# A change to a kernel

A Trainium2 kernel in raw Bass. Each change is traced through the code before it is run; then its result is given, and at the end why.

## The inputs

From the reference program:

~~~python
D_MODEL = 2048
BATCH = 1
SEQ = 256
DEPTH = 1
EPS = 1e-6
NEG_INF = -1e30
FORCE = 1e9
ROPE_THETA = 500000.0
Q_BLOCK = 128
MLA_HEADS = 16
MLA_NOPE = 128
MLA_ROPE = 64
MLA_QK = MLA_NOPE + MLA_ROPE
MLA_V = 128
MLA_Q_RANK = 512
MLA_KV_RANK = 512
NSA_HEADS = 16
NSA_GROUPS = 4
NSA_HPG = NSA_HEADS // NSA_GROUPS
NSA_DK = 192
NSA_DV = 128
NSA_ROPE = NSA_DK // 4
CMP_LEN = 32
CMP_STRIDE = 16
CMP_HIDDEN_K = 4 * NSA_DK
CMP_HIDDEN_V = 4 * NSA_DV
SLC_LEN = 64
SLC_TOPK = 16
WINDOW = 512
SLC_Q_CHUNK = 32
N_BRANCHES = 2
D_FF = -(-8 * D_MODEL // (3 * 256)) * 256
IN_SIZES = (
    MLA_Q_RANK, MLA_KV_RANK, MLA_ROPE,
    NSA_HEADS * NSA_DK,
    NSA_GROUPS * NSA_DK, NSA_GROUPS * NSA_DV,
    NSA_GROUPS * NSA_DK, NSA_GROUPS * NSA_DV,
    NSA_GROUPS * NSA_DK, NSA_GROUPS * NSA_DV,
    NSA_HEADS * 3,
    N_BRANCHES * D_MODEL,
)
D_IN = sum(IN_SIZES)
kernel_name = "hybrid_mla_nsa_gated_swiglu"
~~~

The reference program's inputs, by name, type and shape:

~~~text
x: float32 [1, 256, 2048]
attn_norm_g: float32 [1, 2048]
w_in: float32 [1, 2048, 12144]
mla_q_lat_g: float32 [1, 512]
mla_kv_lat_g: float32 [1, 512]
mla_w_uq: float32 [1, 512, 3072]
mla_w_uk: float32 [1, 512, 2048]
mla_w_uv: float32 [1, 512, 2048]
mla_q_norm_g: float32 [1, 192]
mla_k_norm_g: float32 [1, 192]
nsa_q_norm_g: float32 [1, 192]
nsa_k_norm_g: float32 [1, 3, 192]
cmp_pe_k: float32 [1, 32, 192]
cmp_pe_v: float32 [1, 32, 128]
cmp_k_w1: float32 [1, 6144, 768]
cmp_k_b1: float32 [1, 768]
cmp_k_w2: float32 [1, 768, 192]
cmp_k_b2: float32 [1, 192]
cmp_v_w1: float32 [1, 4096, 512]
cmp_v_b1: float32 [1, 512]
cmp_v_w2: float32 [1, 512, 128]
cmp_v_b2: float32 [1, 128]
w_proj_mla: float32 [1, 2048, 2048]
w_proj_nsa: float32 [1, 2048, 2048]
w_out: float32 [1, 2048, 2048]
ffn_norm_g: float32 [1, 2048]
w_ffn_gate: float32 [1, 2048, 5632]
w_ffn_up: float32 [1, 2048, 5632]
w_ffn_down: float32 [1, 5632, 2048]
~~~

## The kernel

This version passes the check below. Parts that the changes do not touch are left out, as marked.

~~~python
from contextlib import ExitStack, nullcontext
import concourse.bass as bass
from concourse import mybir
F32 = mybir.dt.float32
F32R = mybir.dt.float32r
BF16 = mybir.dt.bfloat16
ALU = mybir.AluOpType
ACT = mybir.ActivationFunctionType
AXX = mybir.AxisListType.X
P = 128
D = 2048
SEQ = 256
TT = SEQ // P
KD = D // P
EPS = 1e-6
HEADS, GROUPS = 16, 4
HPG = HEADS // GROUPS
DK, DV = 192, 128
RANK = 512
MLA_NOPE, MLA_ROT, NSA_ROT = 128, 64, 48
CMP_LEN, CMP_STRIDE = 32, 16
NCMP = (SEQ - CMP_LEN) // CMP_STRIDE + 1
CROWS = GROUPS * NCMP
HID_K, HID_V = 4 * DK, 4 * DV
HALF = DK // 2
D_FF = -(-8 * D // (3 * 256)) * 256
KF = D_FF // P
N = 512
# ... lines 29 to 36 stand in the diff
O_VC = O_KC + GROUPS * DK
O_KS = O_VC + GROUPS * DV
# ... lines 39 to 41 left out
O_GN = O_VW + GROUPS * DV
O_GM = O_GN + HEADS * 3
# ... lines 44 to 50 stand in the diff
                 weight=None, col=None, lhs=None, chunk=None, m=None, width=None, rows=None, step=0, start=0,
                 first=False, last=False, off=None, w=None, c0=None, c1=None, h=None):
        self.kind, self.kinds, self.bank, self.which, self.tile, self.pair = kind, kinds, bank, which, tile, pair
        self.slot, self.job, self.lo, self.hi, self.h = slot, job, lo, hi, h
        self.weight, self.col, self.lhs, self.chunk, self.m, self.width, self.rows = weight, col, lhs, chunk, m, width, rows
        self.step, self.start, self.first, self.last = step, start, first, last
        self.off, self.w, self.c0, self.c1 = off, w, c0, c1
        self.base, self.per, self.ahead = {}, {}, None
class Phase:
    def __init__(self, steps, times=1):
        self.steps, self.times = steps, times
# ... lines 62 to 80 left out
def count(s, i, kind, more=0):
    n, per = s.base.get(kind, 0) + more, s.per.get(kind, 0)
    return i * per + n if per else n
def wait(eng, sem, value):
    if isinstance(value, int) and value <= 0:
        return
    eng.wait_ge(sem, value)
# ... lines 88 to 94 left out
def weave(units, extras):
    steps = []
    for k, u in enumerate(units):
        steps.append(u)
        steps += extras.get(k, [])
    for k in sorted(extras):
        if k >= len(units):
            steps += extras[k]
# ... lines 103 to 121 stand in the diff
        if 1 <= k <= njobs:
            st.append(Step("turn_probs", ("turn_probs",), which=which, job=k - 1))
    return extras
def merge_extras(*many):
    out = {}
    for e in many:
        for k, v in e.items():
            out.setdefault(k, []).extend(v)
    return out
def schedule():
    phases = [Phase([Step("setup", ("fill",))] +
                    [Step("turn_x", ("fill", "sfill"), pair=c, bank=c % 4) for c in range(KD // 2)])]
    b = tile_units("A", "w_in", O_KC, "x", KD, N, 2) + [done("A", "kv", off=0, w=N)]
    b += tile_units("B", "w_in", O_KC + N, "x", KD, N, 2) + [done("B", "kv", off=N, w=N)]
    b += tile_units("A", "w_in", O_KC + 2 * N, "x", KD, 256, 4) + [done("A", "kv", off=2 * N, w=256)]
    krg = tile_units("B", "kr_gates", 0, "x", KD, MLA_ROT + 3 * HEADS, 8)
    b += krg + [done("B", "krg")]
    cq = tile_units("A", "w_in", 0, "x", KD, N, 2)
    b += weave(cq, {0: [Step("turn_kc", ("fill",), slot=0)], 1: [Step("turn_kc", ("fill",), slot=1)],
                    2: [Step("turn_kc", ("fill",), slot=2), Step("turn_vc", ("fill",), slot=0)],
                    3: [Step("turn_vc", ("fill",), slot=1), Step("flat", ("flat",), which="v")], 4: [Step("turn_kc", ("fill",), slot=3)],
                    5: [Step("flat", ("flat",), which="k0")], 6: [Step("flat", ("flat",), which="k1")]})
# ... lines 144 to 150 stand in the diff
    c += weave(fk, {0: [done("B", "hidden_v")],
                    20: [Step("turn_hidden", ("fill", "sfill"), c0=6, c1=10)]})
    ckv = tile_units("B", "w_in", RANK, "x", KD, N, 2)
    w2v = tile_units("A", "cmp_v_w2", 0, "hv", HID_V // P, DV, 4)
    w2k = tile_units("A", "cmp_k_w2", 0, "hk", HID_K // P, DK, 3)
# ... lines 156 to 163 stand in the diff
    u = tile_units("A", "mla_w_uk", 0, "ckv", 4, N, 2, step=N)
    u += tile_units("B", "mla_w_uq", 0, "cq", 4, 2 * DK, 2, step=4 * DK)
# ... lines 166 to 202 stand in the diff
        u += tile_units("B", "w_proj_nsa", 0, "on", KD, N, 2, step=N, start=0 if not back else N)
        ex = {7: [done("A", "gate_n")], 15: [Step("done_y_n", ("tileB", "merged"), bank="B", tile=back)]}
# ... lines 205 to 211 left out
    for n in range(NT):
        bank = "AB"[n % 2]
        what, t = ("turn_h", n - 1) if n else ("turn_merged", NT - 1)
        ex = {k + 1: [Step(what, ("fill", "sfill"), pair=k, tile=t)] for k in range(2)}
# ... lines 216 to 218 left out
        u = tile_units("A", "w_ffn_gate", 0, "x", KD, N, 2, step=N, start=N if back else 0)
        u += tile_units("B", "w_ffn_up", 0, "x", KD, N, 2, step=N, start=N if back else 0)
        ex = {7: [Step("done_ff_gate", ("tileA", "ff"), bank="A")], 15: [done("B", "ff_up")]}
# ... lines 222 to 232 left out
        bank = "AB"[n % 2]
        u = tile_units(bank, "w_ffn_down", n * N, "ff", KF, N, 2)
        ex = {2: [Step("turn_ff", ("fill", "sfill"), pair=0, tile=FT - 1)], 3: [Step("turn_ff", ("fill", "sfill"), pair=1, tile=FT - 1)]} if n == 0 else {}
# ... lines 236 to 238 left out
def build(nc, A, out):
    PH = schedule()
    with ExitStack() as ctx:
# ... lines 242 to 244 left out
        def at(name, shape, dt, off):
# ... lines 246 to 251 left out
        def sb(name, shape, dt=F32):
            return at(name, shape, dt, base[0])
# ... lines 254 to 256 left out
        xT_hi = sb("xT_hi", [P, KD, SEQ], F32R)
        xT_lo = sb("xT_lo", [P, KD, SEQ], F32R)
# ... lines 259 to 285 stand in the diff
            return at(name, shape, dt, FIXED + int(kb * KB))
        latT = [[over(f"lat{w}_{p}", [P, 4, SEQ], F32R, 4 * (2 * w + k)) for k, p in enumerate(("hi", "lo"))] for w in range(2)]
        x_sb = over("x_sb", [P, TT, D], F32, 16)
# ... lines 289 to 292 left out
        fv = [over(f"fv_{p}", [P, CMP_LEN, CROWS], F32R, 46 + 7.5 * k) for k, p in enumerate(("hi", "lo"))]
        lat = over("lat", [P, TT, 2, RANK], F32, 61)
        kv = over("kv", [P, TT, 1280], F32, 69)
        kc_turned = over("kc_turned", [HALF, GROUPS, 2, SEQ], F32, 79)
# ... lines 297 to 302 stand in the diff
        hT = [over(f"hT_{p}", [P, 10, CROWS], F32R, 84 + 2.5 * k) for k, p in enumerate(("hi", "lo"))]
        kc = over("kc", [CROWS, DK], F32, 89)
# ... lines 305 to 307 left out
        qk_m = over("qk_m", [P, TT, 8, DK], F32, 64)
        qkT_m = over("qkT_m", [HALF, 8, 2 * SEQ], F32, 76)
        v_m = over("v_m", [P, TT, HPG, DV], F32, 92)
        on = [over(f"on_{p}", [P, HEADS, SEQ], F32R, 64 + 16 * k) for k, p in enumerate(("hi", "lo"))]
        qkT_n = over("qkT_n", [HALF, 6, 2 * SEQ], F32, 0)
        v_n = over("v_n", [P, TT, 2, DV], F32, 12)
        qk_n = over("qk_n", [P, TT, 6, DK], F32, 96)
# ... lines 315 to 320 left out
        ps = [ctx.enter_context(nc.psum_tensor(f"ps{b}", [P, 512], F32)) for b in range(8)]
        BANK = {"A": (ps[0], ps[1]), "B": (ps[2], ps[3])}
        S, TP, OP, QT = ps[4], ps[5], ps[6], ps[7]
        rx, hrx, msx = small[:, 0:2], small[:, 2:4], small[:, 4:6]
        ms, rs = small[:, 8:24], small[:, 24:40]
        mhalf = small[:, 40:56]
        mx, nm, sm, rc = small[:, 56:59], small[:, 59:62], small[:, 62:65], small[:, 65:68]
        hss, rh, rh2 = small[:, 72:80], small[:, 80:82], small[:, 82:84]
# ... lines 329 to 334 stand in the diff
        x_in = [sem(f"x_in{q}") for q in range(NT)]
        xt_in = sem("xt_in")
# ... lines 337 to 339 left out
        free = {"A": sem("freeA"), "B": sem("freeB")}
        filled, fill_hi, fill_out = sem("filled"), sem("fill_hi"), sem("fill_out")
        ms_ready, rstd_ready, scaled, roped = sem("ms_ready"), sem("rstd_ready"), sem("scaled"), sem("roped")
# ... lines 343 to 345 left out
        scored, negmax, exped, probs = sem("scored"), sem("negmax"), sem("exped"), sem("probs_ready")
        turned, pt_out, valued, o_hi, o_free = sem("turned"), sem("pt_out"), sem("valued"), sem("o_hi"), sem("o_free")
# ... lines 348 to 430 left out
        def split_hi(act, s, i, more, rows, n):
            k = slot_of(s, more)
            act.wait_ge(loaded[k], load_count(s, i, more))
            wait(act, used, count(s, i, "unit", more + 1 - RING))
            nc.scalar.activation(whi[0:rows, k, 0:n], raw[0:rows, k, 0:n], ACT.Copy).then_inc(hi_made, 1)
        def split_lo(dve, s, i, more, rows, n):
            k = slot_of(s, more)
            wait(dve, hi_made, count(s, i, "unit", more + 1))
            nc.vector.tensor_tensor(wlo[0:rows, k, 0:n], raw[0:rows, k, 0:n], whi[0:rows, k, 0:n].bitcast(F32),
# ... lines 440 to 447 stand in the diff
                (rows_sb[0:KD, :], A["attn_norm_g"].rearrange("(c p) -> c p", p=P)),
                (rows_sb[KD:2 * KD, :], A["ffn_norm_g"].rearrange("(c p) -> c p", p=P)),
# ... lines 450 to 465 left out
            def copy(dst, src, **kw):
                return nc.scalar.activation(dst, src, ACT.Copy, **kw)
# ... lines 468 to 474 left out
            for s, i in walk(act, PH):
# ... lines 476 to 548 left out
                elif k in ("done_nsa_k", "done_nsa_q"):
                    act.wait_ge(used, count(s, i, "unit"))
                    h0 = 4 if k == "done_nsa_k" else s.h
                    for t in range(TT):
                        ins = copy(qk_n[:, t, h0:h0 + 2, :], BANK[s.bank][t][:, 0:2 * DK].rearrange("p (h n) -> p h n", h=2),
                                   scale=rx[:, t:t + 1])
                    ins.then_inc(free[s.bank], 1)
                elif k == "done_nsa_v":
                    act.wait_ge(used, count(s, i, "unit"))
                    for t in range(TT):
                        ins = copy(v_n[:, t, :, :], BANK[s.bank][t][:, 0:2 * DV].rearrange("p (h n) -> p h n", h=2),
                                   scale=rx[:, t:t + 1])
                    ins.then_inc(free[s.bank], 1)
                elif k == "done_gate_m":
# ... lines 563 to 565 left out
                    ins.then_inc(free[s.bank], 1)
                elif k == "done_gate_n":
                    act.wait_ge(used, count(s, i, "unit"))
# ... lines 569 to 586 stand in the diff
                    if s.which == "mla":
                        copy(pT[:, 0:3 * P], TP[:, 0:3 * P]).then_inc(pt_out, 1)
                    else:
                        copy(pT[:, 0:3 * P], TP[:, 0:3 * P])
                        copy(pT[0:CROWS, 3 * P:4 * P], TP[0:CROWS, 3 * P:4 * P]).then_inc(pt_out, 1)
                elif k == "values":
                    if s.last:
# ... lines 594 to 596 left out
                        copy(o[:, bass.ds(i * HPG + r, 1), :].rearrange("p a n -> p (a n)"), OP[:, 0:SEQ]).then_inc(o_hi, 1)
                elif k == "turn_merged":
                    hi = mT[0]
                    c0 = (i * 4 if s.tile is None else s.tile * 4) + 2 * s.pair
# ... lines 601 to 626 left out
            act.wait_ge(stored, 16 * NT)
        @block.vector
        def _(dve):
            def fence():
                nc.vector.drain()
            def turn_split(s, i, src, hi, lo, gain=None):
                wait(dve, fill_hi, count(s, i, "sfill", 1))
                for c in range(src.shape[1]):
                    if gain is None:
                        ins = nc.vector.tensor_tensor(lo[:, c, :], src[:, c, :], hi[:, c, :].bitcast(F32), ALU.subtract)
                    else:
# ... lines 638 to 653 stand in the diff
            first = True
            for s, i in walk(dve, PH):
# ... lines 656 to 663 left out
                elif k == "setup":
                    dve.wait_ge(filled, 1)
# ... lines 666 to 685 left out
                elif k == "flat":
# ... lines 687 to 702 left out
                    if s.which == "v":
                        hi, lo = fv[0][:], fv[1][:]
                    else:
                        hi, lo = fk[0][:, c::2, :], fk[1][:, c::2, :]
                    nc.vector.tensor_tensor(lo, flat[0:n], hi.bitcast(F32), ALU.subtract).then_inc(flat_out, 1)
                elif k == "lat_a":
# ... lines 709 to 718 stand in the diff
                        ins = nc.vector.scalar_tensor_tensor(out=lat[:, t, s.which, :], in0=lat[:, t, s.which, :], scalar=rs[:, t:t + 1],
                                                             in1=g_lat[:, s.which, :], op0=ALU.mult, op1=ALU.mult)
                    ins.then_inc(scaled, 1)
# ... lines 722 to 724 left out
                elif k in ("done_hidden_k", "done_hidden_v"):
                    kk = k[-1]
                    c0, n = (0, HID_K) if kk == "k" else (HID_K, HID_V)
# ... lines 728 to 739 left out
                    nc.vector.tensor_tensor(a, a, x, ALU.mult).then_inc(made["arg_" + kk], 1)
# ... lines 741 to 743 left out
                    nc.vector.tensor_tensor(x, a, x, ALU.mult).then_inc(made["hidden_" + kk], 1)
                    fence()
                elif k == "turn_hidden":
                    n = s.c1 - s.c0
                    wait(dve, fill_hi, count(s, i, "sfill", 1))
                    nc.vector.tensor_tensor(hT[1][:, s.c0:s.c1, :], QT[:, 0:n * CROWS].rearrange("p (c n) -> p c n", c=n),
                                            hT[0][:, s.c0:s.c1, :].bitcast(F32), ALU.subtract).then_inc(fill_out, 1)
                elif k == "done_cmp_k":
# ... lines 752 to 758 stand in the diff
                    nc.vector.tensor_tensor(v_c[:], BANK[s.bank][0][0:CROWS, 0:DV], b2[:, DK:], ALU.add).then_inc(free[s.bank], 1)
                elif k == "cmp_norm":
# ... lines 761 to 764 left out
                    hw = NSA_ROT // 2
                    x1, x2 = kc[:, 0:hw], kc[:, hw:2 * hw]
                    t = [rot[0:CROWS, 2, 32 * q:32 * q + hw] for q in range(4)]
                    for q, (xx, cs) in enumerate(((x1, cos_c), (x2, sin_c), (x2, cos_c), (x1, sin_c))):
                        nc.vector.tensor_tensor(t[q], xx, cs[:], ALU.mult)
# ... lines 770 to 813 stand in the diff
                    n = 2 if s.which == "mla" else 3
# ... lines 815 to 824 left out
                    nc.vector.tensor_scalar(Pb[:, P:3 * P], Pb[:, P:3 * P], rc[:, 1:2], None, ALU.mult).then_inc(probs, 1)
# ... lines 826 to 846 left out
                elif k == "done_y_n":
# ... lines 848 to 853 left out
                    nc.vector.tensor_tensor(mt[:], mt[:], m, ALU.add).then_inc(made["merged"], 1)
                elif k == "turn_merged":
                    c0 = (i * 4 if s.tile is None else s.tile * 4) + 2 * s.pair
                    turn_split(s, i, FB[s.pair][:, :].rearrange("p (c n) -> p c n", c=2), mT[0][:, bass.ds(c0, 2), :], mT[1][:, bass.ds(c0, 2), :])
                elif k == "done_h":
# ... lines 859 to 863 left out
                    ins.then_inc(free[s.bank], 1)
# ... lines 865 to 871 stand in the diff
                               gcols[:, KD + c0:KD + c0 + 2])
                elif k == "h_norm":
                    nc.vector.tensor_reduce(msh, hss.rearrange("p (t n) -> p t n", t=TT), AXX, ALU.add)
                    fence()
                    nc.vector.tensor_scalar(msh, msh, 1.0 / D, EPS, ALU.mult, ALU.add).then_inc(h_ms, 1)
# ... lines 877 to 879 left out
                    nc.vector.tensor_tensor(hs2, rh, rh2, ALU.mult).then_inc(h_rstd, 1)
# ... lines 881 to 883 left out
                        ins = nc.vector.scalar_tensor_tensor(out=ft[:, t, :], in0=ft[:, t, :], scalar=1.0, in1=BANK["A"][t][:, :],
                                                             op0=ALU.add, op1=ALU.mult)
# ... lines 886 to 890 left out
                        ins = nc.vector.scalar_tensor_tensor(out=ft[:, t, :], in0=ft[:, t, :], scalar=hs2[:, t:t + 1], in1=BANK["B"][t][:, :],
                                                             op0=ALU.mult, op1=ALU.mult)
                    ins.then_inc(free["B"], 1)
                elif k == "turn_ff":
                    c0 = (i * 4 if s.tile is None else s.tile * 4) + 2 * s.pair
                    turn_split(s, i, FB[s.pair][:, :].rearrange("p (c n) -> p c n", c=2), fT[0][:, bass.ds(c0, 2), :], fT[1][:, bass.ds(c0, 2), :])
                elif k == "done_down":
# ... lines 898 to 901 left out
                    ins.then_inc(free[s.bank], 1)
        @block.gpsimd
        def _(pool):
            def fence():
# ... lines 906 to 911 stand in the diff
            rsqrt(rx, msx, TT).then_inc(x_rstd, 1)
            pool.wait_ge(const, 16 * (NCONST - NFIRST))
# ... lines 914 to 920 stand in the diff
                    rsqrt(rs[0:CROWS, 0:1], ms[0:CROWS, 0:1], 1, CROWS).then_inc(cmp_rstd, 1)
# ... lines 922 to 948 stand in the diff
                return nc.tensor.transpose(dst, src, ident[0:rows, 0:rows])
# ... lines 950 to 954 left out
            for s, i in walk(pe, PH):
                k = s.kind
                if k in PAIRED:
                    pe.wait_ge(fill_out, count(s, i, "fill", -1))
                elif "fill" in s.kinds and k not in ("setup", "turn_x"):
                    pe.wait_ge(fill_out, count(s, i, "fill"))
# ... lines 961 to 994 left out
                elif k == "turn_x":
                    pe.wait_ge(x_in[s.pair // 2], 16)
                    pe.wait_ge(fill_out, max(1, count(s, i, "fill") - 3))
                    turn_pair(x_sb, 2 * s.pair * P, FB[s.bank]).then_inc(filled, 1)
                elif k == "turn_kc":
                    pe.wait_ge(free["A"], 2)
                    pe.wait_ge(free["B"], 1)
# ... lines 1002 to 1005 left out
                    ins.then_inc(filled, 1)
# ... lines 1007 to 1013 stand in the diff
                    for c in range(s.c0, s.c1):
                        ins = turn(QT[:, (c - s.c0) * CROWS:(c - s.c0 + 1) * CROWS], hid[:, c * P:(c + 1) * P], CROWS)
                    ins.then_inc(filled, 1)
                elif k == "turn_cmp":
                    pe.wait_ge(cmp_normed, 1)
# ... lines 1019 to 1035 stand in the diff
                    mm(S[:, 0:P], identb[:], maskb[:], start=True, stop=False)
                    mm(S[:, 2 * P:3 * P], identb[:], maskb[:], start=False, stop=False)
# ... lines 1038 to 1046 left out
                        ins = mm(S[:, P:3 * P], q[1], T[:, kk, c * SEQ:(c + 1) * SEQ], start=False, stop=c == 1)
                    ins.then_inc(scored, 1)
# ... lines 1049 to 1054 stand in the diff
                        ins = turn(TP[0:CROWS, 3 * P:4 * P], Pb[:, 3 * P:3 * P + CROWS])
                    ins.then_inc(turned, 1)
                elif k == "values":
                    pe.wait_ge(pt_out, count(s, i, "values", 1))
# ... lines 1059 to 1062 left out
                    if start:
                        pe.wait_ge(o_free, count(s, i, "head", 1))
# ... lines 1065 to 1076 left out
                    pe.wait_ge(free["AB"[s.tile % 2]], count(s, i, "tile" + "AB"[s.tile % 2]))
                    turn_pair(h, s.tile * N + 2 * s.pair * P, FB[s.pair]).then_inc(filled, 1)
                elif k == "turn_ff":
                    pe.wait_ge(free["B"], count(s, i, "tileB"))
# ... lines 1081 to 1122 left out
~~~

## The check

Each version is built for the chip and then run in the instruction-level simulator with its race detector on. The run must end, and the outputs must be finite and agree with the reference within bounds. A version can fail by a data race, a semaphore race, a deadlock, NaN or inf, wrong values, a read of memory that it has not written, or a refusal by the build. The simulator fills memory that was never written with NaN and refuses most reads of bytes that still belong to an earlier tile.

## Change 1, to the kernel above

~~~diff
--- before.py
+++ after.py
@@ -29,8 +29,8 @@
 NT = D // N
 FT = D_FF // N
 SCALE = DK ** -0.5
-MASKED = -1e30
-FLOOR = 1e28
+MASKED = -1e34
+LOWEST = -1e26
 O_KR = 2 * RANK
 O_Q = O_KR + MLA_ROT
 O_KC = O_Q + HEADS * DK
@@ -44,7 +44,7 @@
 D_IN = O_GM + 2 * D
 RING = 4
 SLOT = 1024
-AHEAD = 2
+AHEAD = 3
 NCONST, NFIRST = 22, 5
 class Step:
     def __init__(self, kind, kinds=(), bank=None, which=None, tile=None, pair=None, slot=None, job=None, lo=None, hi=None,
@@ -103,19 +103,24 @@
     return steps
 def done(bank, what, **about):
     return Step("done_" + what, ("tile" + bank,), bank=bank, **about)
-def piece(which, lo, hi, part):
-    kinds = {"a": ("norm_a",), "b": ("norm_b", "rope")}[part]
-    return Step("norm_" + part, kinds, which=which, lo=lo, hi=hi)
-def turn_head(which, slot):
-    return Step("turn_head", ("fill",), which=which, slot=slot)
-def jobs(which, njobs, at):
+def k_sq(which):
+    return Step("k_sq", ("ms",) + ("rope",) * (which == "mla"), which=which)
+def k_scale(which):
+    return Step("k_scale", ("scale",) + ("rope",) * (which == "nsa"), which=which)
+def q_sq(which, h):
+    return Step("q_sq", ("ms", "rope"), which=which, h=h)
+def turn_heads(which, a, b, before=0):
+    return Step("turn_heads", ("fill", "fill"), which=which, lo=a, hi=b, job=before)
+def jobs(which, njobs, at, turns):
     extras = {}
     for k in range(njobs + 2):
         st = extras.setdefault(at[k], [])
         if 1 <= k <= njobs:
             st.append(Step("probs", ("probs",), which=which, job=k - 1))
+        if k in turns:
+            st.insert(0, turn_heads(which, *turns[k], max(0, k - 1)))
         if k < njobs:
-            st.append(Step("scores", ("scores",), which=which, job=k))
+            st.append(Step("scores", ("scores",), which=which, job=k, lo=2 if k in turns else 0))
         if k >= 2:
             last = which == "mla" or (k - 2) % 2 == 1
             st.append(Step("values", ("values",) + ("head",) * last, which=which, job=k - 2, last=last))
@@ -144,7 +149,7 @@
     b += [done("A", "lat", which=0)]
     phases.append(Phase(b))
     fv = tile_units("B", "cmp_v_w1", 0, "fv", CMP_LEN, HID_V, 2)
-    c = weave(fv, {2: [Step("lat_a", ("norm_a",), which=0)], 5: [Step("lat_b", ("norm_b",), which=0)],
+    c = weave(fv, {1: [Step("gains")], 2: [Step("lat_a", ("ms",), which=0)], 5: [Step("lat_b", ("scale",), which=0)],
                    8: [Step("turn_lat", ("fill", "sfill"), which=0, pair=0)], 10: [Step("turn_lat", ("fill", "sfill"), which=0, pair=1)],
                    12: [Step("load_b")]})
     fk = tile_units("A", "cmp_k_w1", 0, "fk", CMP_LEN * 2, HID_K, 1, rows=HALF)
@@ -156,8 +161,8 @@
     c += weave(ckv, {0: [done("A", "hidden_k")], 1: w2v + [done("A", "cmp_v")],
                      4: [Step("turn_hidden", ("fill", "sfill"), c0=0, c1=4)], 5: [Step("turn_hidden", ("fill", "sfill"), c0=4, c1=6)],
                      6: w2k + [done("A", "cmp_k")],
-                     7: [done("B", "lat", which=1), Step("cmp_norm", ("cmp_norm",)), Step("lat_a", ("norm_a",), which=1),
-                         Step("lat_b", ("norm_b",), which=1),
+                     7: [done("B", "lat", which=1), Step("cmp_norm", ("cmp_norm",)), Step("lat_a", ("ms",), which=1),
+                         Step("lat_b", ("scale",), which=1),
                          Step("turn_lat", ("fill", "sfill"), which=1, pair=0), Step("turn_lat", ("fill", "sfill"), which=1, pair=1),
                          Step("turn_cmp", ("fill",))]})
     phases.append(Phase(c))
@@ -166,37 +171,28 @@
     u += tile_units("A", "mla_w_uq", 2 * DK, "cq", 4, 2 * DK, 2, step=4 * DK)
     u += tile_units("B", "mla_w_uv", 0, "ckv", 4, N, 2, step=N)
     u += tile_units("A", "w_in", O_GM, "x", KD, N, 2, step=N)
-    ex = {1: [done("A", "mla_k")],
-          2: [piece("mla", 4, 8, "a")],
-          3: [done("B", "mla_q", h=0)],
-          4: [piece("mla", 4, 8, "b")],
-          5: [done("A", "mla_q", h=2), piece("mla", 0, 2, "a")],
-          7: [done("B", "mla_v"), piece("mla", 0, 2, "b"), piece("mla", 2, 4, "a")],
-          8: [turn_head("mla", 4), piece("mla", 2, 4, "b")],
-          9: [turn_head("mla", 0), turn_head("mla", 5)],
-          10: [turn_head("mla", 1)],
-          11: [turn_head("mla", 6), turn_head("mla", 2)],
-          12: [turn_head("mla", 7)], 13: [turn_head("mla", 3)],
-          16: [done("A", "gate_m")]}
-    phases.append(Phase(weave(u, merge_extras(ex, jobs("mla", HPG, [10, 11, 12, 13, 14, 15]))), GROUPS))
+    ex = {1: [done("A", "mla_k"), k_sq("mla")],
+          2: [k_scale("mla")],
+          3: [done("B", "mla_q", h=0), q_sq("mla", 0)],
+          5: [done("A", "mla_q", h=2), q_sq("mla", 2)],
+          7: [done("B", "mla_v"), turn_heads("mla", HPG, 0)],
+          15: [done("A", "gate_m")]}
+    jb = jobs("mla", HPG, [8, 9, 10, 11, 13, 15], {k: (HPG + k + 1, k + 1) for k in range(HPG - 1)})
+    phases.append(Phase(weave(u, merge_extras(ex, jb)), GROUPS))
     u = tile_units("A", "ks_kw", 0, "x", KD, 2 * DK, 2, step=DK)
     u += tile_units("B", "vs_vw", 0, "x", KD, 2 * DV, 4, step=DV)
     u += tile_units("A", "w_in", O_Q, "x", KD, 2 * DK, 2, step=4 * DK)
     u += tile_units("B", "w_in", O_Q + 2 * DK, "x", KD, 2 * DK, 2, step=4 * DK)
     u += tile_units("A", "w_proj_mla", 0, "om", KD, N, 2, step=N)
-    ex = {7: [done("A", "nsa_k")],
-          8: [piece("nsa", 4, 6, "a")],
-          10: [piece("nsa", 4, 6, "b")],
+    ex = {7: [done("A", "nsa_k"), k_sq("nsa")],
+          9: [k_scale("nsa")],
           11: [done("B", "nsa_v")],
-          16: [turn_head("nsa", 4)], 17: [turn_head("nsa", 5)],
-          19: [done("A", "nsa_q", h=0), piece("nsa", 0, 2, "a")],
-          21: [piece("nsa", 0, 2, "b")],
-          25: [turn_head("nsa", 0)], 26: [turn_head("nsa", 1)],
-          27: [done("B", "nsa_q", h=2), piece("nsa", 2, 4, "a")],
-          28: [piece("nsa", 2, 4, "b")],
-          30: [turn_head("nsa", 2)], 31: [turn_head("nsa", 3)],
-          40: [done("A", "y_m")]}
-    jb = jobs("nsa", 2 * HPG, [27, 28, 29, 30, 31, 32, 33, 34, 35, 35])
+          14: [turn_heads("nsa", 4, 5)],
+          19: [done("A", "nsa_q", h=0), q_sq("nsa", 0)],
+          22: [turn_heads("nsa", 0, 1)],
+          27: [done("B", "nsa_q", h=2), q_sq("nsa", 2)],
+          35: [done("A", "y_m")]}
+    jb = jobs("nsa", 2 * HPG, [23, 24, 26, 28, 30, 31, 32, 33, 34, 35], {4: (2, 3)})
     phases.append(Phase(weave(u, merge_extras(ex, jb)), GROUPS))
     def merged(back):
         u = tile_units("A", "w_in", O_GM + D, "x", KD, N, 2, step=N, start=0 if not back else N)
@@ -259,27 +255,25 @@
         PB_OFF = base[0]
         Pbs = sb("probs", [P, 2, N])
         pT = sb("pT", [P, N])
-        rot = sb("rot", [P, 4, 256])
+        rot = sb("rot", [P, 4, 128])
         ident = sb("ident", [P, P])
         identb = sb("identb", [P, P], BF16)
         maskb = sb("maskb", [P, P], BF16)
         cmaskb = sb("cmaskb", [P, TT, GROUPS, CROWS], BF16)
-        cos_m = sb("cos_m", [P, TT, MLA_ROT // 2])
-        sin_m = sb("sin_m", [P, TT, MLA_ROT // 2])
         cos_n = sb("cos_n", [P, TT, NSA_ROT // 2])
         sin_n = sb("sin_n", [P, TT, NSA_ROT // 2])
         cos_c = sb("cos_c", [CROWS, NSA_ROT // 2])
         sin_c = sb("sin_c", [CROWS, NSA_ROT // 2])
         g_head = sb("g_head", [P, 6, DK])
         gcols = sb("gcols", [P, 2 * KD])
-        peT_k = sb("peT_k", [HALF, 2, CMP_LEN])
-        peT_v = sb("peT_v", [P, CMP_LEN])
         kr = sb("kr", [P, TT, MLA_ROT])
         gates = sb("gates", [P, HEADS, 2, 3])
         kcT = sb("kcT_cmp", [HALF, 2, CROWS])
         v_c = sb("v_c", [CROWS, DV])
-        junk = sb("junk", [P, DK])
-        small = sb("small", [P, 192])
+        junk = sb("junk", [P, 4, DK])
+        rot_m = sb("rot_m", [P, 4, TT, MLA_ROT // 2])
+        rot_n = sb("rot_n", [P, 4, TT, NSA_ROT // 2])
+        small = sb("small", [P, 208])
         FIXED = base[0]
         KB = 1024
         def over(name, shape, dt, kb):
@@ -297,6 +291,10 @@
         vc_turned = over("vc_turned", [P, GROUPS, SEQ], F32, 87)
         flat = over("flat", [P, CMP_LEN, CROWS], F32, 91)
         g_lat = over("g_lat", [P, 2, RANK], F32, 98.5)
+        cos_m = over("cos_m", [P, TT, MLA_ROT // 2], F32, 102.5)
+        sin_m = over("sin_m", [P, TT, MLA_ROT // 2], F32, 102.75)
+        peT_k = over("peT_k", [HALF, 2, CMP_LEN], F32, 103)
+        peT_v = over("peT_v", [P, CMP_LEN], F32, 103.25)
         hid = over("hid", [CROWS, HID_K + HID_V], F32, 69)
         hid_a = over("hid_a", [CROWS, HID_K + HID_V], F32, 74)
         b1 = over("b1", [CROWS, HID_K + HID_V], F32, 79)
@@ -329,6 +327,9 @@
         gsig = small[:, 88:88 + 96]
         msh = small[:, 84:86]
         hs2 = small[:, 86:88]
+        ms_q, rq = ms[:, 8:16], rs[:, 8:16]
+        neg_rq = small[:, 184:200].rearrange("p (r n) -> p r n", n=4)
+        ms_kr = small[:, 200:202]
         const = sem("const")
         const0 = sem("const0")
         bias_in = sem("bias_in")
@@ -440,8 +441,19 @@
                                     ALU.subtract).then_inc(split, 1)
         FB = [QT, TP, S, OP]
         PAIRED = ("turn_merged", "turn_h", "turn_ff")
+        def bank_of_queries(s):
+            return "AB"[(s.h == 0) == (s.which == "mla")]
         def head_view(which):
-            return (qk_m, qkT_m, cos_m, sin_m, MLA_NOPE, MLA_ROT // 2) if which == "mla" else (qk_n, qkT_n, cos_n, sin_n, 0, NSA_ROT // 2)
+            return (qk_m, qkT_m, rot_m, MLA_NOPE, MLA_ROT // 2) if which == "mla" else (qk_n, qkT_n, rot_n, 0, NSA_ROT // 2)
+        def query(s):
+            return s.job if s.which == "mla" else s.job // 2
+        def branches(s):
+            b = [(0, P, 0), (P, 3 * P, 1)]
+            return b + [(3 * P, 3 * P + CROWS, s.job % 2)] if s.which == "nsa" else b
+        def order(s):
+            if s.which == "mla":
+                return (0, 1)
+            return (1, 2, 0) if s.job % 2 else (0, 1, 2)
         @block.scalar
         def _(act):
             consts = (
@@ -569,18 +581,17 @@
                     for t in range(TT):
                         ins = nc.scalar.activation(mt[:, t, :], BANK[s.bank][t][:, :], ACT.Tanh, scale=hrx[:, t:t + 1])
                     ins.then_inc(free[s.bank], 1)
-                elif k == "turn_head":
-                    if s.slot % 2 == 0:
-                        wait(act, filled, count(s, i, "fill", 1))
-                        copy(head_view(s.which)[1][:, s.slot, :], QT[0:HALF, :]).then_inc(fill_out, 1)
+                elif k == "turn_heads":
+                    act.wait_ge(filled, count(s, i, "fill", 1))
+                    copy(head_view(s.which)[1][:, s.lo, :], QT[0:HALF, :]).then_inc(fill_out, 1)
                 elif k == "scores":
                     Pb = Pbs[:, s.job % 2, :]
                     act.wait_ge(negmax, count(s, i, "scores", 1))
-                    nc.scalar.activation(Pb[:, 0:P], S[:, 0:P], ACT.Exp, bias=nm[:, 0:1], scale=SCALE, accum_out=sm[:, 0:1])
-                    ins = nc.scalar.activation(Pb[:, P:3 * P], S[:, P:3 * P], ACT.Exp, bias=nm[:, 1:2], scale=SCALE, accum_out=sm[:, 1:2])
-                    if s.which == "nsa":
-                        ins = nc.scalar.activation(Pb[:, 3 * P:3 * P + CROWS], S[:, 3 * P:3 * P + CROWS], ACT.Exp, bias=nm[:, 2:3],
-                                                   scale=SCALE, accum_out=sm[:, 2:3])
+                    for n, (c0, c1, tile) in enumerate(branches(s)):
+                        m = 2 * query(s) + tile
+                        o = order(s)[n]
+                        ins = nc.scalar.activation(Pb[:, c0:c1], S[:, c0:c1], ACT.Exp, bias=nm[:, o:o + 1], scale=rq[:, m:m + 1],
+                                                   accum_out=sm[:, n:n + 1])
                     ins.then_inc(exped, 1)
                 elif k == "turn_probs":
                     act.wait_ge(turned, count(s, i, "turn_probs", 1))
@@ -638,16 +649,17 @@
                         ins = nc.vector.scalar_tensor_tensor(out=lo[:, c, :], in0=src[:, c, :], scalar=gain[:, c:c + 1],
                                                              in1=hi[:, c, :].bitcast(F32), op0=ALU.mult, op1=ALU.subtract)
                 ins.then_inc(fill_out, 1)
-            def square_sum(x, acc, j=None):
-                j = junk[0:x.shape[0], 0:x.shape[1]] if j is None else j
-                nc.vector.tensor_tensor_reduce(j, x, x, 1.0, 0.0, ALU.mult, ALU.add, acc)
-                fence()
-            nc.vector.memset(junk[:, 0:8], 0.0).then_inc(o_free, 1)
+            def square_sum(x, acc, j):
+                wide = not isinstance(j, int)
+                nc.vector.tensor_tensor_reduce(j if wide else junk[0:x.shape[0], j, 0:x.shape[1]], x, x, 1.0, 0.0, ALU.mult, ALU.add, acc)
+                if wide:
+                    fence()
+            nc.vector.memset(junk[:, 0, 0:8], 0.0).then_inc(o_free, 1)
             fence()
             for q in range(NT):
                 dve.wait_ge(x_in[q], 16)
                 for t in range(TT):
-                    square_sum(x_sb[:, t, q * N:(q + 1) * N], hss[:, t * NT + q:t * NT + q + 1], rot[:, 0:2, :].rearrange("p a n -> p (a n)"))
+                    square_sum(x_sb[:, t, q * N:(q + 1) * N], hss[:, t * NT + q:t * NT + q + 1], rot[:].rearrange("p a n -> p (a n)"))
             nc.vector.tensor_reduce(msx, hss.rearrange("p (t n) -> p t n", t=TT), AXX, ALU.add)
             fence()
             nc.vector.tensor_scalar(msx, msx, 1.0 / D, EPS, ALU.mult, ALU.add).then_inc(ms_x, 1)
@@ -709,10 +721,10 @@
                     b = "AB"[s.which]
                     dve.wait_ge(free[b], count(s, i, "tile" + b))
                     for t in range(TT):
-                        square_sum(lat[:, t, s.which, :], ms[:, t:t + 1], rot[:, 0:2, :].rearrange("p a n -> p (a n)"))
+                        square_sum(lat[:, t, s.which, :], ms[:, t:t + 1], rot[:].rearrange("p a n -> p (a n)"))
                     nc.vector.tensor_scalar(ms[:, 0:2], ms[:, 0:2], 1.0 / RANK, EPS, ALU.mult, ALU.add).then_inc(ms_ready, 1)
                 elif k == "lat_b":
-                    dve.wait_ge(rstd_ready, count(s, i, "norm_a"))
+                    dve.wait_ge(rstd_ready, count(s, i, "ms"))
                     if s.which == 0:
                         dve.wait_ge(const, 16 * (NCONST - NFIRST))
                     for t in range(TT):
@@ -752,7 +764,8 @@
                     dve.wait_ge(used, count(s, i, "unit"))
                     nc.vector.tensor_tensor(kc[:], BANK[s.bank][0][0:CROWS, 0:DK], b2[:, 0:DK], ALU.add).then_inc(free[s.bank], 1)
                     fence()
-                    square_sum(kc[:], ms[0:CROWS, 0:1])
+                    square_sum(kc[:], ms[0:CROWS, 0:1], 0)
+                    fence()
                     nc.vector.tensor_scalar(ms[0:CROWS, 0:1], ms[0:CROWS, 0:1], 1.0 / DK, EPS, ALU.mult, ALU.add).then_inc(made["cmp_k"], 1)
                 elif k == "done_cmp_v":
                     dve.wait_ge(used, count(s, i, "unit"))
@@ -770,44 +783,84 @@
                     fence()
                     nc.vector.tensor_tensor(x1, t[0], t[1], ALU.subtract)
                     nc.vector.tensor_tensor(x2, t[2], t[3], ALU.add).then_inc(cmp_normed, 1)
-                elif k == "norm_a":
+                    fence()
+                elif k == "gains":
+                    dve.wait_ge(const, 16 * (NCONST - NFIRST))
+                    def with_query(kg, qg, rotated, plain):
+                        nc.vector.scalar_tensor_tensor(out=g_head[:, kg, plain], in0=g_head[:, kg, plain], scalar=SCALE, in1=g_head[:, qg, plain],
+                                                       op0=ALU.mult, op1=ALU.mult)
+                        nc.vector.tensor_scalar(g_head[:, kg, rotated], g_head[:, kg, rotated], SCALE, None, ALU.mult)
+                    def rotation(table, cos, sin, g, start, hw):
+                        for n, (cs, g0) in enumerate(((cos, start), (sin, start + hw), (cos, start + hw), (sin, start))):
+                            nc.vector.tensor_tensor(table[:, n, :, :], cs[:], g_head[:, g, g0:g0 + hw].unsqueeze(1).to_broadcast([P, TT, hw]), ALU.mult)
+                    with_query(1, 0, slice(MLA_NOPE, DK), slice(0, MLA_NOPE))
+                    for kg in (3, 4, 5):
+                        with_query(kg, 2, slice(0, NSA_ROT), slice(NSA_ROT, DK))
+                    rotation(rot_m, cos_m, sin_m, 0, MLA_NOPE, MLA_ROT // 2)
+                    rotation(rot_n, cos_n, sin_n, 2, 0, NSA_ROT // 2)
+                    fence()
+                    hw = MLA_ROT // 2
+                    for t in range(TT):
+                        square_sum(kr[:, t, :], ms_kr[:, t:t + 1], t)
+                    fence()
+                    nc.vector.tensor_tensor(kr[:], kr[:], g_head[:, 1, MLA_NOPE:DK].unsqueeze(1).to_broadcast([P, TT, MLA_ROT]), ALU.mult)
+                    fence()
+                    x1, x2 = kr[:, :, 0:hw], kr[:, :, hw:2 * hw]
+                    q4 = [junk[:, q, 0:TT * hw].rearrange("p (t n) -> p t n", t=TT) for q in range(4)]
+                    for q, (xx, cs) in enumerate(((x1, cos_m), (x2, sin_m), (x2, cos_m), (x1, sin_m))):
+                        nc.vector.tensor_tensor(q4[q], xx, cs[:], ALU.mult)
+                    fence()
+                    nc.vector.tensor_tensor(x1, q4[0], q4[1], ALU.subtract)
+                    nc.vector.tensor_tensor(x2, q4[2], q4[3], ALU.add)
+                    fence()
+                elif k == "k_sq":
                     X = head_view(s.which)[0]
                     dve.wait_ge(free["A"], count(s, i, "tileA"))
-                    dve.wait_ge(free["B"], count(s, i, "tileB"))
-                    if s.which == "mla" and s.lo == HPG:
+                    n, w = (HPG, MLA_NOPE) if s.which == "mla" else (2, DK)
+                    for t in range(TT):
+                        for q in range(n):
+                            square_sum(X[:, t, 4 + q, 0:w], ms[:, t * n + q:t * n + q + 1], (t * n + q) % 4)
+                        if n == 4 or t == 1:
+                            fence()
+                    if s.which == "mla":
                         for t in range(TT):
-                            nc.vector.tensor_copy(X[:, t, HPG:2 * HPG, MLA_NOPE:DK], kr[:, t, :].unsqueeze(1).to_broadcast([P, HPG, MLA_ROT]))
+                            nc.vector.tensor_scalar(ms[:, t * n:t * n + n], ms[:, t * n:t * n + n], ms_kr[:, t:t + 1], None, ALU.add)
                         fence()
-                    n = s.hi - s.lo
+                    nc.vector.tensor_scalar(ms[:, 0:TT * n], ms[:, 0:TT * n], 1.0 / DK, EPS, ALU.mult, ALU.add).then_inc(ms_ready, 1)
+                elif k == "k_scale":
+                    X = head_view(s.which)[0]
+                    n, w = (HPG, MLA_NOPE) if s.which == "mla" else (2, DK)
+                    dve.wait_ge(rstd_ready, count(s, i, "ms"))
                     for t in range(TT):
                         for q in range(n):
-                            square_sum(X[:, t, s.lo + q, :], ms[:, t * n + q:t * n + q + 1])
-                    nc.vector.tensor_scalar(ms[:, 0:TT * n], ms[:, 0:TT * n], 1.0 / DK, EPS, ALU.mult, ALU.add).then_inc(ms_ready, 1)
-                elif k == "norm_b":
-                    X = head_view(s.which)[0]
-                    n = s.hi - s.lo
-                    dve.wait_ge(rstd_ready, count(s, i, "norm_a"))
-                    for t in range(TT):
-                        for q in range(n):
-                            g = {"mla": 0 if s.lo < 4 else 1, "nsa": 2 if s.lo < 4 else 4 + q}[s.which]
-                            x = X[:, t, s.lo + q, :]
-                            ins = nc.vector.scalar_tensor_tensor(out=x, in0=x, scalar=rs[:, t * n + q:t * n + q + 1], in1=g_head[:, g, :],
+                            x = X[:, t, 4 + q, 0:w]
+                            ins = nc.vector.scalar_tensor_tensor(out=x, in0=x, scalar=rs[:, t * n + q:t * n + q + 1],
+                                                                 in1=g_head[:, 1 if s.which == "mla" else 4 + q, 0:w],
                                                                  op0=ALU.mult, op1=ALU.mult)
                     ins.then_inc(scaled, 1)
-                elif k == "turn_head":
-                    if s.slot % 2 == 1:
-                        wait(dve, filled, count(s, i, "fill", 1))
-                        nc.vector.tensor_copy(head_view(s.which)[1][:, s.slot, :], QT[0:HALF, :]).then_inc(fill_out, 1)
+                elif k == "q_sq":
+                    X = head_view(s.which)[0]
+                    b = bank_of_queries(s)
+                    dve.wait_ge(free[b], count(s, i, "tile" + b))
+                    m = ms_q[:, 2 * s.h:2 * s.h + 4]
+                    for q in range(2):
+                        for t in range(TT):
+                            square_sum(X[:, t, s.h + q, :], m[:, 2 * q + t:2 * q + t + 1], 2 * q + t)
+                    fence()
+                    nc.vector.tensor_scalar(m, m, 1.0 / DK, EPS, ALU.mult, ALU.add).then_inc(ms_ready, 1)
+                elif k == "turn_heads":
+                    dve.wait_ge(filled, count(s, i, "fill", 2))
+                    nc.vector.tensor_copy(head_view(s.which)[1][:, s.hi, :], TP[0:HALF, :]).then_inc(fill_out, 1)
                 elif k == "scores":
                     dve.wait_ge(scored, count(s, i, "scores", 1))
-                    nc.vector.tensor_reduce(mx[:, 0:1], S[:, 0:P], AXX, ALU.max)
-                    nc.vector.tensor_reduce(mx[:, 1:2], S[:, P:3 * P], AXX, ALU.max)
-                    n = 2
-                    if s.which == "nsa":
-                        nc.vector.tensor_reduce(mx[:, 2:3], S[:, 3 * P:3 * P + CROWS], AXX, ALU.max)
-                        n = 3
-                    fence()
-                    nc.vector.tensor_scalar(nm[:, 0:n], mx[:, 0:n], -SCALE, FLOOR, ALU.mult, ALU.min).then_inc(negmax, 1)
+                    dve.wait_ge(rstd_ready, count(s, i, "ms"))
+                    br = branches(s)
+                    for (c0, c1, _), o in zip(br, order(s)):
+                        nc.vector.tensor_reduce(mx[:, o:o + 1], S[:, c0:c1], AXX, ALU.max)
+                    fence()
+                    r, start = query(s), s.job % 2 if s.which == "nsa" else 0
+                    nc.vector.scalar_tensor_tensor(out=nm[:, 0:len(br)], in0=mx[:, 0:len(br)], scalar=LOWEST,
+                                                   in1=neg_rq[:, r, start:start + len(br)], op0=ALU.max, op1=ALU.mult).then_inc(negmax, 1)
                 elif k == "probs":
                     Pb = Pbs[:, s.job % 2, :]
                     dve.wait_ge(exped, count(s, i, "probs", 1))
@@ -865,7 +918,7 @@
                     fence()
                     for t in range(TT):
                         square_sum(h[:, t, s.tile * N:(s.tile + 1) * N], hss[:, t * NT + s.tile:t * NT + s.tile + 1],
-                                   rot[:, 0:2, :].rearrange("p a n -> p (a n)"))
+                                   rot[:].rearrange("p a n -> p (a n)"))
                 elif k == "turn_h":
                     c0 = s.tile * 4 + 2 * s.pair
                     turn_split(s, i, FB[s.pair][:, :].rearrange("p (c n) -> p c n", c=2), xT_hi[:, c0:c0 + 2, :], xT_lo[:, c0:c0 + 2, :],
@@ -906,6 +959,18 @@
                 nc.gpsimd.drain()
             def rsqrt(dst, src, n, rows=P):
                 return nc.gpsimd.tensor_tensor(dst, src, mhalf[0:rows, 0:n], ALU.pow)
+            def rotate(X, h0, start, hw, tables, before):
+                x1 = X[:, :, h0:h0 + 2, start:start + hw]
+                x2 = X[:, :, h0:h0 + 2, start + hw:start + 2 * hw]
+                t = [rot[:, q, 0:TT * 2 * hw].rearrange("p (t n h) -> p t n h", t=TT, n=2) for q in range(4)]
+                for q, x in enumerate((x1, x2, x2, x1)):
+                    nc.gpsimd.tensor_tensor(t[q], x, tables[q].unsqueeze(2).to_broadcast([P, TT, 2, hw]), ALU.mult)
+                fence()
+                if before:
+                    before()
+                nc.gpsimd.tensor_tensor(x1, t[0], t[1], ALU.subtract)
+                nc.gpsimd.tensor_tensor(x2, t[2], t[3], ALU.add).then_inc(roped, 1)
+                fence()
             nc.gpsimd.memset(mhalf, -0.5)
             fence()
             pool.wait_ge(ms_x, 1)
@@ -914,7 +979,7 @@
             for s, i in walk(pool, PH):
                 k = s.kind
                 if k == "lat_a":
-                    pool.wait_ge(ms_ready, count(s, i, "norm_a", 1))
+                    pool.wait_ge(ms_ready, count(s, i, "ms", 1))
                     rsqrt(rs[:, 0:TT], ms[:, 0:TT], TT).then_inc(rstd_ready, 1)
                 elif k == "done_cmp_k":
                     pool.wait_ge(made["cmp_k"], 1)
@@ -922,27 +987,32 @@
                 elif k == "h_norm":
                     pool.wait_ge(h_ms, 1)
                     rsqrt(rh, msh, TT).then_inc(h_pow, 1)
-                elif k == "norm_a":
-                    n = TT * (s.hi - s.lo)
-                    pool.wait_ge(ms_ready, count(s, i, "norm_a", 1))
+                elif k == "k_sq":
+                    n = TT * (HPG if s.which == "mla" else 2)
+                    pool.wait_ge(ms_ready, count(s, i, "ms", 1))
                     rsqrt(rs[:, 0:n], ms[:, 0:n], n).then_inc(rstd_ready, 1)
-                elif k == "norm_b":
-                    X, _, cos, sin, start, hw = head_view(s.which)
-                    n = s.hi - s.lo
-                    pool.wait_ge(scaled, count(s, i, "norm_b", 1))
-                    x1 = X[:, :, s.lo:s.hi, start:start + hw]
-                    x2 = X[:, :, s.lo:s.hi, start + hw:start + 2 * hw]
-                    c = cos[:].unsqueeze(2).to_broadcast([P, TT, n, hw])
-                    sn = sin[:].unsqueeze(2).to_broadcast([P, TT, n, hw])
-                    t = [rot[:, q, 0:TT * n * hw].rearrange("p (t n h) -> p t n h", t=TT, n=n) for q in range(4)]
-                    nc.gpsimd.tensor_tensor(t[0], x1, c, ALU.mult)
-                    nc.gpsimd.tensor_tensor(t[1], x2, sn, ALU.mult)
-                    nc.gpsimd.tensor_tensor(t[2], x2, c, ALU.mult)
-                    nc.gpsimd.tensor_tensor(t[3], x1, sn, ALU.mult)
-                    fence()
-                    nc.gpsimd.tensor_tensor(x1, t[0], t[1], ALU.subtract)
-                    nc.gpsimd.tensor_tensor(x2, t[2], t[3], ALU.add).then_inc(roped, 1)
-                    fence()
+                    if s.which == "mla":
+                        fence()
+                        for t in range(TT):
+                            ins = nc.gpsimd.tensor_tensor(qk_m[:, t, HPG:2 * HPG, MLA_NOPE:DK],
+                                                          kr[:, t, :].unsqueeze(1).to_broadcast([P, HPG, MLA_ROT]),
+                                                          rs[:, t * HPG:(t + 1) * HPG].unsqueeze(2).to_broadcast([P, HPG, MLA_ROT]), ALU.mult)
+                        ins.then_inc(roped, 1)
+                elif k == "k_scale" and s.which == "nsa":
+                    pool.wait_ge(scaled, count(s, i, "scale", 1))
+                    rotate(qk_n, 4, 0, NSA_ROT // 2, (cos_n[:], sin_n[:], cos_n[:], sin_n[:]), None)
+                elif k == "q_sq":
+                    X, _, tables, start, hw = head_view(s.which)
+                    b = bank_of_queries(s)
+                    pool.wait_ge(free[b], count(s, i, "tile" + b))
+                    rotate(X, s.h, start, hw, [tables[:, n] for n in range(4)], lambda: pool.wait_ge(ms_ready, count(s, i, "ms", 1)))
+                    q = slice(2 * s.h, 2 * s.h + 4)
+                    rsqrt(rq[:, q], ms_q[:, q], 4)
+                    fence()
+                    r = rq[:, q].rearrange("p (r n) -> p r n", n=2)
+                    for c in (0, 2):
+                        ins = nc.gpsimd.tensor_scalar(neg_rq[:, s.h:s.h + 2, c:c + 2], r, -1.0, None, ALU.mult)
+                    ins.then_inc(rstd_ready, 1)
         @block.tensor
         def _(pe):
             def turn(dst, src, rows=P):
@@ -1007,7 +1077,7 @@
                 elif k == "turn_vc":
                     turn_pair(kv, GROUPS * DK + 2 * s.slot * P, QT).then_inc(filled, 1)
                 elif k == "turn_lat":
-                    pe.wait_ge(scaled, count(s, i, "norm_b"))
+                    pe.wait_ge(scaled, count(s, i, "scale"))
                     turn_pair(lat[:, :, s.which, :], 2 * s.pair * P, QT).then_inc(filled, 1)
                 elif k == "turn_hidden":
                     pe.wait_ge(made["hidden_" + ("k" if s.c0 < 6 else "v")], 1)
@@ -1019,17 +1089,21 @@
                     for c in range(2):
                         ins = turn(QT[0:HALF, c * CROWS:(c + 1) * CROWS], kc[:, c * HALF:(c + 1) * HALF], CROWS)
                     ins.then_inc(filled, 1)
-                elif k == "turn_head":
+                elif k == "turn_heads":
                     X = head_view(s.which)[0]
                     pe.wait_ge(roped, count(s, i, "rope"))
-                    for c in range(2):
-                        for t in range(TT):
-                            ins = turn(QT[0:HALF, c * SEQ + t * P:c * SEQ + (t + 1) * P], X[:, t, s.slot, c * HALF:(c + 1) * HALF])
-                    ins.then_inc(filled, 1)
+                    pe.wait_ge(scaled, count(s, i, "scale"))
+                    if s.job:
+                        pe.wait_ge(pt_out, count(s, i, "turn_probs"))
+                    for slot, bank in ((s.lo, QT), (s.hi, TP)):
+                        for c in range(2):
+                            for t in range(TT):
+                                ins = turn(bank[0:HALF, c * SEQ + t * P:c * SEQ + (t + 1) * P], X[:, t, slot, c * HALF:(c + 1) * HALF])
+                        ins.then_inc(filled, 1)
                 elif k == "scores":
                     T = head_view(s.which)[1]
                     r, kk = (s.job, HPG + s.job) if s.which == "mla" else (s.job // 2, HPG + s.job % 2)
-                    pe.wait_ge(fill_out, count(s, i, "fill"))
+                    pe.wait_ge(fill_out, count(s, i, "fill", -s.lo))
                     wait(pe, exped, count(s, i, "scores"))
                     def mm(dst, l, rr, **kw):
                         return nc.tensor.matmul(dst, l, rr, skip_group_check=True, **kw)
@@ -1049,6 +1123,7 @@
                 elif k == "turn_probs":
                     Pb = Pbs[:, s.job % 2, :]
                     pe.wait_ge(probs, count(s, i, "turn_probs", 1))
+                    pe.wait_ge(fill_out, count(s, i, "fill"))
                     for q in range(3):
                         ins = turn(TP[:, q * P:(q + 1) * P], Pb[:, q * P:(q + 1) * P])
                     if s.which == "nsa":
~~~

### Trace

1. Hunks in order.
 - Constants: `MASKED` -1e34, `LOWEST` -1e26 replaces `FLOOR`; `AHEAD` 2 to 3 with `RING` 4.
 - Step makers: `k_sq`, `k_scale`, `q_sq`, `turn_heads` (two fills) replace `piece` and `turn_head`; `jobs` takes `turns`.
 - Schedule: `gains` added; MLA and NSA weaves rewritten.
 - SBUF: `rot` halved, `junk` grown, `rot_m`, `rot_n` new; `cos_m`, `sin_m`, `peT_k`, `peT_v` move to the overlay; `small` 208 wide.
 - Helpers `query`, `branches`, `order`.
 - ACT: `turn_heads` copies from QT; exps use scale `rq`.
 - DVE: `square_sum` without inner fence, `gains`, `k_sq`, `k_scale`, `q_sq`, the TP copy, the maxima.
 - Pool: `rotate`, `k_sq`, `q_sq`.
 - PE: `turn_heads` into QT and TP, `scores` waits `fill_out` less `s.lo`, `turn_probs` waits `fill_out`.

2. Masking: can the new constants overflow? `rq` is at most 1e-6 ** -0.5 = 1000, so -1e34 * 1000 = -1e37, inside fp32. A fully masked row has max(-1e34, -1e26) = -1e26, bias 1e26 * rq, and exp of about -1e34 * rq, which is 0. The old pair also gave 0 there, so the printed arithmetic keeps the same input to the sum.

3. `AHEAD = 3`: at unit u the split of u+3 waits `count(s, i, "unit", more + 1 - RING)`, with more = 3 giving the number of units before u. That is the release of unit u-1, whose slot (u+3) % 4 matches. Unit u-1 needs, among others, splits and bank releases that precede it, and no cycle shows here. The wrap code is left out.

4. Overlay: `g_lat` ends at 98.5 + 4 = 102.5 KB; `cos_m` 256 B to 102.75, `sin_m` to 103, `peT_k` to 103.25, `peT_v` 128 B after it. The printed later tenant is `qk_n` (96 to 105 KB), first written in the NSA phase, after `gains` has read the tables. Fixed space changes by -2048 - 512 - 384 + 2304 + 1024 + 768 + 64 = +1216 B; the total cannot be formed.

5. `small`: `gsig` ends at 184, `neg_rq` takes 184..199, `ms_kr` 200..201, within 208. `ms_q` is columns 8..15 of `ms`, while MLA `k_sq` uses columns 0..7. `rot` at 128 wide holds `TT * 2 * hw` = 128, and the compression use ends at 32 * 3 + 24 = 120.

6. `junk` without fences: MLA `k_sq` uses slots 0..3 per t, then `if n == 4 or t == 1: fence()`. NSA uses 0, 1, 2, 3 then fences; `q_sq` uses 2q + t, also 0..3, then fences. Reuse is closed by drains. `cmp_norm` now ends in `fence()` before `lat_a` overwrites the whole of `rot`.

7. Pool against DVE on the queries: does `rotate` overwrite X while the square sums read it? Its first four multiplies only read X; then `before()` waits `ms_ready`, which the DVE raises after its fence. Only afterwards are x1 and x2 written. The MLA key tail is written after the same semaphore, on columns 128..191, while the DVE scales 0..127.

8. Gains: keys take SCALE times the query gain on the plain part and SCALE on the rotated part; `rot_m` and `rot_n` carry the query gain of the rotated part as (cos g1, sin g2, cos g2, sin g1), matching x1, x2, x2, x1. `ms_kr` is formed before kr is multiplied. The algebra holds.

9. `order` for NSA: job odd gives (1, 2, 0) with start 1, so columns carry tiles t1, t0, t1. Branch 0 (t0) uses 1, branch 1 (t1) uses 2, branch 2 (t1) uses 0. Correct. For an even job the columns are t0, t1, t0, also correct.

10. TP now has two users in the attention phases. `turn_probs` waits `pe.wait_ge(fill_out, count(s, i, "fill"))`, so the DVE copy has left TP. `turn_heads` waits `pt_out` when `s.job` is not 0; at k = 1 no probability transpose of this iteration precedes it. That pair is ordered.

11. `scores` and `s.lo`: which fills does it need? In MLA `turns` is {0: (5, 1), 1: (6, 2), 2: (7, 3)}. Job 1 reads slots 1 and 5, turned at k = 0; the two fills skipped at k = 1 are slots 6 and 2, for job 2. At k = 3 nothing is skipped. MLA is right: turning happens one job early.

12. NSA: `jobs("nsa", 2 * HPG, [...], {4: (2, 3)})`. At k = 4 the list becomes turn_heads(2, 3), probs(3), scores(job 4, lo = 2), values(2), turn_probs(3), all after unit 30. `scores` computes `r = s.job // 2` = 2 and reads query slot 2 of `qkT_n`. That is the slot turned in this same step, not one for a later job.

13. Numbers: let F fills precede the iteration. Heads 4, 5 at unit 14 make F+2, heads 0, 1 at 22 make F+4, heads 2, 3 at 30 make F+6. `pe.wait_ge(fill_out, count(s, i, "fill", -s.lo))` asks for F+6-2 = F+4. PE already waited for F+4 on entering this `turn_heads`, so the wait adds nothing.

14. Does another wait order ACT's `copy(head_view(s.which)[1][:, s.lo, :], QT[0:HALF, :])` into slot 2 before the score matmul? `wait(pe, exped, count(s, i, "scores"))` covers job 3's exp, placed at unit 28, ahead of the copy in ACT's stream. `roped`, `scaled` and `pt_out` (through job 2) concern earlier work. No unit lies between the two steps, and `turn_probs`, which waits for all fills, comes after `scores`. PE's own transposes to QT are not ACT's write to SBUF. The Trainium skill's architecture overview says engines run in parallel and synchronize only through semaphores, so nothing orders this write and this read.

15. Contents of slot 2 then: in group 0 bytes at 0 KB that earlier belonged to `latT`, later the previous group's query. Job 5 has lo = 0 and waits F+6, so only job 4 is exposed. Lines between the mask matmuls and the score matmuls are left out, but `r` and the wait are printed.

16. Weighing: gains, junk reuse, TP sharing and masks hold on printed lines. The certain fault is the missing order between ACT's write of `qkT_n` slot 2 and PE's read for NSA job 4, in every group. Wrong values could follow, yet the unordered pair itself is met first. The forecast is that the race detector stops this version in the first NSA group.

Verdict before the run: it fails with a data race (chance of passing: 5 in 100).

### Result

The version failed with a data race.

~~~text
RaceCondition: Single-core race (core 0)
WRITE(qkT_n_112) without proper synchronization with prior op READ(qkT_n_112) which is PE instruction #2749, but this WRITE is only synchronized with PE instructions through #2740.
Prior Instruction I-8320 :  PE Matmult out=[dt.float32@ps4_set:[[512, 128], [1, 128]]] in=[dt.float32@qkT_n_112_set+2048:[[3072, 96], [1, 128]], dt.float32@qkT_n_112_set+1024:[[3072, 96], [1, 128]]] start_tensor_calc=False stop_tensor_calc=False tile_size=(128, 128) tile_position=(0, 0) 
Current Instruction I-2954 : ACT Activation wait:S[filled]>=R[Activation_tmp_2951] out=[dt.float32@qkT_n_112_set+1024:[[3072, 96], [1, 512]]] in=[dt.float32@ps7_set:[[512, 96], [1, 512]], 0, 1, 0] func=ActivationFunctionType.Copy  update:S[fill_out]++1
~~~

## Trying a fix

Steps 13 and 14 found this fault. The message's `qkT_n_112_set+1024` is slot 2 (2 * 512 elements): ACT's copy writes it ordered only after PE #2740, while PE Matmult #2749 already reads it beside key slot 4, `+2048`, as NSA job 4 does.

~~~diff
--- before.py
+++ after.py
@@ -121,5 +121,5 @@
             st.insert(0, turn_heads(which, *turns[k], max(0, k - 1)))
         if k < njobs:
-            st.append(Step("scores", ("scores",), which=which, job=k, lo=2 if k in turns else 0))
+            st.append(Step("scores", ("scores",), which=which, job=k, lo=2 if k in turns and which == "mla" else 0))
         if k >= 2:
             last = which == "mla" or (k - 2) % 2 == 1
~~~

NSA job 4 now has `lo` 0, so PE waits for F+6, both copies of its own `turn_heads`, before reading slot 2. MLA turns heads one job early and keeps its skip. Both copies stand before `scores` in the ACT and DVE streams and need only `filled`, so no cycle appears. No space or count changes. The remaining risk is a fault in later phases or in left-out lines that the early stop hid. Chance of passing: 85 in 100.

The patched version passed the check.

The patched version's pass bears out the missing wait; it was not run on a chip. The patch cures the fault: `fill_out` is raised by both ACT and DVE, so F+6 is the least count that proves the slot 2 copy done. It gives up NSA's skip, so job 4 also waits for slot 3, which it does not read. Turning the pair one job earlier, as MLA does, could be another way.

## Why change 1 failed

The rule comes from the code: `-s.lo` is sound where the heads just turned belong to a later job. Before the change, `count(s, i, "fill")` made the scores wait for every fill.

A chip could be harmed too (not run): the Trainium skill's page "Trainium Architecture — The Big Picture" says engines run in parallel and synchronize only through semaphores, so stale queries could be scored.

The trace in hindsight. The forecast was right, for the real cause; steps 12 to 14 decided it.

Step 15 is false in "bytes at 0 KB": `qkT_n` starts there, but slot 2 lies at 4 to 6 KB, inside the bytes of `lat0_lo`. Step 1 is too broad in "`square_sum` without inner fence": when `j` is not an integer it still ends in `fence()`. The +1216 B, the 102.5 KB for `g_lat` and the MLA table of turns hold.

Step 3 leaned on the left-out wrap code. Step 16's "first NSA group" is not shown by the message. The patched version's pass in the simulator supports the closings on gains, `junk`, `TP` and masks; it proves nothing about a chip.

To carry over. When a consumer's semaphore wait is relaxed by a count of "recent" fills, check for each job that every fill it reads is proved by the lower count or by another wait. Where several engines raise the semaphore in no fixed order, a partial count alone does not tell which fill is done.
